# A change to a kernel

A Trainium2 kernel in raw Bass for eight cores. Each change is traced through the code before it is run; then its result is given, and at the end why.

## The inputs

From the reference program:

~~~python
D_MODEL = 1024
BATCH = 2
SEQ = 8192
DEPTH = 1
GRID_W = 64
D_MIX = D_MODEL
D_ATT = D_MIX // 2
D_HG = D_MIX - D_ATT
ATT_HEADS = 8
ATT_HEAD_DIM = D_ATT // ATT_HEADS
HG_HEADS = 4
HG_HEAD_DIM = D_HG // HG_HEADS
WIN_ROWS_MAX = 8
WIN_COLS = 16
Q_BLOCK_W = 16
K_BLOCK_W = 32
HG_CHUNK = 64
IN_WIDTHS = (D_ATT, D_ATT, D_ATT, D_ATT, D_HG, D_HG, D_HG, D_HG, D_HG)
D_IN = sum(IN_WIDTHS)
LN_EPS = 1e-5
RMS_EPS = 1e-6
DEEPNORM_ALPHA = (2.0 * DEPTH) ** 0.25
DEEPNORM_BETA = (8.0 * DEPTH) ** -0.25
def setup_inputs(seed: int = 0) -> dict:
    key = jax.random.key(seed)
    ks = jax.random.split(key, 12)
    x = jax.random.normal(ks[0], (BATCH, SEQ, D_MODEL), jnp.float32)
    col_scale = np.ones((D_IN,), np.float32)
    off = np.cumsum((0,) + IN_WIDTHS)
    col_scale[off[2]:off[3]] = DEEPNORM_BETA
    col_scale[off[7]:off[8]] = DEEPNORM_BETA
    w_in = jax.random.normal(ks[1], (DEPTH, D_MODEL, D_IN), jnp.float32) * (D_MODEL ** -0.5) * jnp.asarray(col_scale)
    b_in = 0.02 * jax.random.normal(ks[2], (DEPTH, D_IN), jnp.float32)
    rpb = 0.1 * jax.random.normal(ks[3], (DEPTH, ATT_HEADS, 2 * WIN_ROWS_MAX - 1, 2 * WIN_COLS - 1), jnp.float32)
    lb_fwd_logits = 0.5 * jax.random.normal(ks[4], (DEPTH + 1, D_HG), jnp.float32)
    lb_bwd_logits = 0.5 * jax.random.normal(ks[5], (DEPTH + 1, D_HG), jnp.float32)
    hg_norm_gain = 1.0 + 0.02 * jax.random.normal(ks[6], (DEPTH, D_HG), jnp.float32)
    w_out = jax.random.normal(ks[7], (DEPTH, D_MIX, D_MODEL), jnp.float32) * (D_MIX ** -0.5) * DEEPNORM_BETA
    b_out = 0.02 * jax.random.normal(ks[8], (DEPTH, D_MODEL), jnp.float32)
    ln_gain = 1.0 + 0.02 * jax.random.normal(ks[9], (DEPTH, D_MODEL), jnp.float32)
    ln_bias = 0.02 * jax.random.normal(ks[10], (DEPTH, D_MODEL), jnp.float32)
    return {"x": x, "w_in": w_in, "b_in": b_in, "rpb": rpb,
            "lb_fwd_logits": lb_fwd_logits, "lb_bwd_logits": lb_bwd_logits,
            "hg_norm_gain": hg_norm_gain, "w_out": w_out, "b_out": b_out,
            "ln_gain": ln_gain, "ln_bias": ln_bias}
~~~

## The kernel

This version passes the check below. Parts that the changes do not touch are left out, as marked.

~~~python
import numpy as np
from contextlib import ExitStack
import concourse.bass as bass
import concourse.mybir as mybir
from concourse.bass_utils import run_bass_kernel_spmd
F32 = mybir.dt.float32
BF16 = mybir.dt.bfloat16
U8 = mybir.dt.uint8
AF = mybir.ActivationFunctionType
ALU = mybir.AluOpType
NCORES = 8
SEQ = 8192
DM = 1024
HALO = 512
NLOC = 2048
NTOK = NLOC + 2 * HALO
NT = NTOK // 128
ALPHA = 2.0 ** 0.25
LN_EPS = 1e-5
RMS_EPS = 1e-6
NEG = -30000.0
# ... lines 22 to 28 stand in the diff
JO = (0, 3, 1, 2)
TP = (0, 1, 2, 2)
TYPES = (0, 2, 1)
TW = 896
def kt_w(kt):
    return 16 * (KT_Q[kt][1] - KT_Q[kt][0])
def unit(n):
    d, s = n // 20, n % 20
    gi, h = s // 4, s % 4
    return d, (gi if d == 0 else 5 - gi), h, gi >= 1
def loc(n):
    if n < 0:
        return 0
    return 16 * (n // 20) + max(0, n % 20 - 3)
def build_nc():
    nc = bass.Bass("TRN2", target_bir_lowering=False)
    d_xT = nc.dram_tensor("xT", [DM, NTOK], F32, kind="ExternalInput").ap()
    d_xN = nc.dram_tensor("xN", [NLOC, DM], F32, kind="ExternalInput").ap()
# ... lines 47 to 59 left out
    def A(name, shape, dtype, at=None):
        nb = int(np.prod(shape[1:])) * {F32: 4, BF16: 2, U8: 1}[dtype]
        off = pos[0] if at is None else at
        if at is None:
            pos[0] = off + (nb + 63) // 64 * 64
        assert off + nb <= SIZE, (name, off, nb)
        return nc.alloc_sbuf_tensor_at(name, list(shape), dtype, offset=abase + off)
    PS = nc.alloc_psum_tensor("ps", [128, 2, 512], F32)
    PV = [nc.alloc_psum_tensor(f"pv{i}", [128, 2, 512], F32) for i in range(2)]
    PR = [nc.alloc_psum_tensor(f"pr{i}", [128, 512], F32) for i in range(2)]
    BZ, BQ = PS[:, 0, :], PS[:, 1, :]
    BY = PV[0]
    BT, BA = PV[1][:, 0, :], PV[1][:, 1, :]
    BV, BO = PR[0][:, :], PR[1][:, :]
    def bkv(n):
        return PV[0][:, 0, :] if n < 20 else BV
    CST = A("cst", [128, NCST], F32)
    DER = A("der", [128, 44], F32)
    LBT = A("lbt", [128, 8], F32)
    IDENT = A("ident", [128, 128], BF16)
    ONESF = A("onesf", [128, 128], F32)
    M64 = A("m64", [128, 512], BF16)
    MSK = [A(f"msk{d}", [128, 128], U8) for d in range(2)]
    bvh_at = pos[0]
    BVH = A("bvh", [128, 512], F32)
    BO16 = A("bo16", [1, DM], BF16, at=bvh_at)
    ONES16 = A("ones16", [1, 128], BF16)
    OA = A("oa", [128, 4, NLOC], BF16)
    w_at = pos[0]
    W = [A(f"w{i}", [128, 8, 512], BF16) for i in range(5)]
    LNP = A("lnp", [128, 2 * DM], F32, at=w_at)
    STG = A("stg", [128, 2 * TW], F32, at=w_at + 4 * 8192)
    x_at = pos[0]
    XT = A("xt", [128, 6, 8, 512], BF16)
    ra = pos[0]
    NVX = 40 * 512 + 64
    VX = A("vx", [128, NVX], BF16)
# ... lines 97 to 109 stand in the diff
    X = [A(f"x{i}", [128, 520], F32) for i in range(2)]
    Y1 = [A(f"y{i}", [128, 512], F32) for i in range(2)]
    SIG = [A(f"sig{i}", [128, 512], F32) for i in range(2)]
    KE = [A(f"ke{i}", [128, 512], BF16) for i in range(2)]
    QE = [A(f"qe{i}", [128, 512], BF16) for i in range(2)]
    KET = [A(f"ket{i}", [128, 512], BF16) for i in range(2)]
    at_at = pos[0]
    AT = [[A(f"at{d}{i}", [128, 512], BF16) for i in range(2)] for d in range(2)]
    RS = A("rs", [128, 512], F32, at=at_at)
    S16 = [A(f"s16{i}", [128, 512], BF16) for i in range(2)]
    YR = A("yr", [128, 3, 128], F32)
    YC = A("yc", [128, 4, 128], F32)
    TOT = [[A(f"tot{d}{h}", [128, 41], F32, at=4 * C_ID + 192 * (4 * d + h)) for h in range(4)] for d in range(2)]
    PSM = [A(f"psm{i}", [128, 4], F32) for i in range(2)]
    CM = [A(f"cm{i}", [128, 4], F32) for i in range(2)]
    MV = [A(f"mv{i}", [128, 17], F32) for i in range(2)]
    VH = A("vh", [128, 20, 512], BF16)
    QS = A("qs", [128, 4, 4, 512], BF16)
    of_at = pos[0]
    OF = A("of", [128, 4, 4, 512], F32)
    OH = [A(f"oh{i}", [128, 4, 512], BF16, at=x_at + 4096 * i) for i in range(2)]
    GE = [A(f"ge{i}", [128, 512], F32, at=x_at + 5 * 8192 + 2048 * i) for i in range(2)]
    O32 = [A(f"o32{i}", [128, 512], F32, at=x_at + 5 * 8192 + 4096 + 2048 * i) for i in range(2)]
    LNB = [A(f"lnb{i}", [128, DM], F32, at=(x_at + 4 * 8192 + 4096 * i) if i < 2 else (of_at + 3 * 8192 + 4096 * (i - 2)))
           for i in range(4)]
    win = d_win.rearrange("(k p) c -> p k c", p=128)
    wout = d_wout.rearrange("(k p) c -> p k c", p=128)
    xTv = d_xT.rearrange("(k p) t -> p k t", p=128)
    def cc(i):
        return CST[:, i:i + 1]
    def dc(i):
        return DER[:, i:i + 1]
# ... lines 142 to 148 stand in the diff
             "vsc vto vsu vps vke vqe vat vst vvh vo vad vgt2 voh vr vb vag").split()
    with ExitStack() as es:
        S = {n: es.enter_context(nc.semaphore("s_" + n)) for n in names}
        block = es.enter_context(nc.Block())
        def tab_of(u):
            return 3 * (u // 4) + TP[u % 4]
        def nk_of(u):
            return 0 if u // 4 == 3 else (2 if u % 4 == 3 else 1)
        kbank, qbank, gbank = [(20 + i) % 2 for i in range(5)], [25 % 2], [26 % 2]
        at = 27
        for u in range(15):
            kbank += [(at + i) % 2 for i in range(nk_of(u))]
            at += nk_of(u) + 2
            qbank.append((at - 2) % 2)
            gbank.append((at - 1) % 2)
# ... lines 164 to 175 stand in the diff
                    ins = e.matmul(out, lhsT=lhs(k), rhs=rhs(k), start=(k == 0), stop=(k == 7))
                ins.then_inc(sig, 1)
            e.wait_ge(S["wv"], 32)
            for t in range(20):
# ... lines 180 to 186 stand in the diff
                w = lambda k: W[1][:, k, hp * 128:(hp + 1) * 128]
                if i == 0:
                    for half, (g, c0) in enumerate(((0, 256), (5, 0))):
                        for k in range(8):
                            ins = e.matmul(PR[b][:, half * 256:half * 256 + 256], lhsT=w(k), rhs=XT[:, g, k, c0:c0 + 256],
                                           start=(k == 0), stop=(k == 7))
                    ins.then_inc(S["ak"], 1)
# ... lines 194 to 210 stand in the diff
            e.wait_ge(S["wq"], 16)
            qblk(0)
            def scores(u, i):
                hp, j = u // 4, JO[u % 4]
                c = 0
                for kt in STEPS[i]:
                    q0, w = KT_Q[kt][0] * 16, kt_w(kt)
                    for hh in range(2):
                        ins = e.matmul(PS[:, hh, c:c + w],
                                       lhsT=KX[hp % 2][64 * hh:64 * hh + 64, j, kt * 128:(kt + 1) * 128],
                                       rhs=QT[u % 2][64 * hh:64 * hh + 64, q0:q0 + w], start=True, stop=True)
                    c += w
                ins.then_inc(S["sc"], 1)
            def values(u, i):
                hp, j = u // 4, JO[u % 4]
                e.wait_ge(S[("mula", "mulb", "mulc")[i]], u + 1)
                if i == 0 and u == 0:
                    e.wait_ge(S["vva"], 20)
                    e.wait_ge(S["ipool"], 1)
# ... lines 230 to 236 stand in the diff
                    last = len(STEPS[i]) - 1
                    o = (kt * 4 + j) * 512 + hp * 128
                    for nd in range(2):
                        for hh in range(2):
                            lhs = VX[:, o + 64 * hh:o + 64 * hh + 64] if nd == 0 else VX[:, 40 * 512:]
                            ins = e.matmul(PV[u % 2][64 * hh:64 * hh + 64, nd, q0:q0 + w], lhsT=lhs, rhs=P16[i][:, hh, c:c + w],
                                           start=(i == 0 and x == 0), stop=(i == 2 and x == last), skip_group_check=True,
                                           tile_position=(0, 64 * hh))
                    c += w
                ins.then_inc(S["pv"], 1)
            def first(u):
                e.wait_ge(S["qev"], u + 1)
                if u % 4 == 0:
                    e.wait_ge(S["kev"], 5 * (u // 4 + 1))
                if u > 0:
                    e.wait_ge(S["exc"], u)
                scores(u, 0)
# ... lines 254 to 256 left out
            for u in range(16):
# ... lines 258 to 260 left out
                e.wait_ge(S["exa"], u + 1)
# ... lines 262 to 265 left out
                e.wait_ge(S["exb"], u + 1)
# ... lines 267 to 273 left out
            def zblk(n):
                d, g, h, _ = unit(n)
                if n == 0:
                    e.wait_ge(S["wzf"], 16)
                    e.wait_ge(S["xg0l"], 16)
                    e.wait_ge(S["exc"], 16)
                elif n == 20:
                    e.wait_ge(S["wzb"], 16)
                if n > 0:
                    e.wait_ge(S["ae"], n)
                block8(BZ, lambda k: W[4 if d == 0 else 2][:, k, h * 128:(h + 1) * 128], lambda k: XT[:, g, k, :], S["pz"])
            def qhblk(n):
                d, g, h, _ = unit(n)
                if n == 4:
                    e.wait_ge(S["wqh"], 16)
                    e.wait_ge(S["exc"], 16)
                else:
                    e.wait_ge(S["aqv"], loc(n) - 1)
                block8(BQ, lambda k: W[1][:, k, h * 128:(h + 1) * 128], lambda k: XT[:, g, k, :], S["pq"])
            def vblk(T):
                b = 1 if T in (1, 3) else 0
                if T == 0:
                    e.wait_ge(S["wi"], 16)
# ... lines 297 to 303 stand in the diff
            def ghblk(n):
                d, g, h, _ = unit(n)
                x = loc(n) - 16
                if x == 1:
                    e.wait_ge(S["wgh"], 16)
                    e.wait_ge(S["aqv"], 16)
                else:
                    e.wait_ge(S["vgt2"], x - 1)
                block8(BQ, lambda k: W[3][:, k, h * 128:(h + 1) * 128], lambda k: XT[:, g, k, :], S["pg"])
            def omat(n):
                d, g, h, _ = unit(n)
                x = loc(n)
                e.wait_ge(S["vat"], x)
                e.wait_ge(S["gs"], 2 * x)
                if x == 1:
                    e.wait_ge(S["vvh"], 4)
                elif x <= 17:
                    e.wait_ge(S["aof"], x - 1)
                else:
                    e.wait_ge(S["vo"], x - 17)
                for m in range(4):
                    c = slice(m * 128, m * 128 + 128)
                    e.matmul(BO[:, c], lhsT=VH[:, (g % 5) * 4 + m, h * 128:(h + 1) * 128], rhs=AT[d][n % 2][:, c],
                             start=(m == 0), stop=False, skip_group_check=True)
                    ins = e.matmul(BO[:, c], lhsT=S16[n % 2][:, c], rhs=QE[n % 2][:, c], start=False, stop=(m == 3), skip_group_check=True)
                ins.then_inc(S["pO"], 1)
            def tmat(n):
# ... lines 331 to 337 stand in the diff
                    c = slice(m * 128, m * 128 + 128)
                    ins = e.matmul(BT[:, c], lhsT=KE[n % 2][:, c], rhs=IDENT[:, :], start=True, stop=True)
                ins.then_inc(S["pT"], 1)
                if not local:
                    return
                x = loc(n)
                e.wait_ge(S["vqe"], x)
                if x > 1:
                    e.wait_ge(S["vat"], x - 1)
                if x > 18:
                    e.wait_ge(S["alns"], x - 18)
                for m in range(4):
                    for hf in range(2):
                        ks = slice(m * 128 + 64 * hf, m * 128 + 64 * hf + 64)
                        c = slice(m * 128, m * 128 + 128) if hf == d else ks
                        ins = e.matmul(BA[64 * hf:64 * hf + 64, c], lhsT=KE[n % 2][:, ks], rhs=QE[n % 2][:, c], start=True, stop=True,
                                       tile_position=(0, 64 * hf))
                ins.then_inc(S["pA"], 1)
            def kvmat(n):
# ... lines 357 to 361 left out
                for m in range(4):
                    c = slice(m * 128, m * 128 + 128)
# ... lines 364 to 421 left out
        def _(e):
            e.wait_ge(S["lbs"], 1)
            e.activation(out=LBT[:, :], in_=LBT[:, :], func=AF.Exp, scale=-1.0).then_inc(S["lbe"], 1)
            def table(t, hh):
                if hh == 0:
                    e.wait_ge(S["tab"], 16 * (t + 1))
                e.activation(out=T16[t % 2][:, hh, :], in_=STG[:, hh * TW:(hh + 1) * TW], func=AF.Exp).then_inc(S["tabx"], 1)
            xw = {0: "xg0h", 1: "xg1", 3: "xg2", 5: "xg3", 7: "xg4", 9: "xg5l"}
            for t in range(20):
                kt, a = t // 2, t % 2
                g, c0 = (kt + 1) // 2, 256 * ((kt + 1) % 2)
                if a == 0:
                    if kt in xw:
                        e.wait_ge(S[xw[kt]], 16)
                    if kt >= 3:
                        e.wait_ge(S["av"], 2 * (kt - 2))
                e.activation(out=XS[kt % 3][:, :, a, :].rearrange("p k (r c) -> p k r c", c=32),
                             in_=XT[:, g, :, c0:c0 + 256].rearrange("p k (r c) -> p k r c", c=64)[:, :, :, 32 * a:32 * a + 32],
                             func=AF.Identity).then_inc(S["axs"], 1)
            table(0, 0)
            table(0, 1)
            nk = [0]
            def kevac(hp, i):
                nk[0] += 1
                e.wait_ge(S["ak"], nk[0])
                if i == 0 and hp >= 2:
                    e.wait_ge(S["sc"], 12 * (hp - 1))
                b = kbank[nk[0] - 1]
                def wins(dst, r0, src, nr):
                    for aa in range(2):
                        ins = e.activation(
                            out=dst[:, 2 * aa:2 * aa + 2, r0 * 32:(r0 + nr) * 32].rearrange("p b (r c) -> p b r c", c=32),
                            in_=bass.AP(PR[b], src + 24 * aa, [[512, 128], [8, 2], [64, nr], [1, 32]]), func=AF.Identity, bias=cc(C_KA + hp))
                    return ins
                if i == 0:
                    wins(KX[hp % 2], 0, 0, 4)
                    wins(KX[hp % 2], 36, 256, 4).then_inc(S["kev"], 1)
                else:
                    wins(KX[hp % 2], 4 + 8 * (i - 1), 0, 8).then_inc(S["kev"], 1)
            def qevac(u):
                e.wait_ge(S["aq"], u + 1)
# ... lines 463 to 476 stand in the diff
                if x >= 2:
                    e.wait_ge(S[("mula", "mulb", "mulc")[(x - 2) % 3]], (x - 2) // 3 + 1)
                w = 496 if i == 2 else 464
                e.activation(out=PX[x % 2][:, :, 0:w], in_=PS[:, :, 0:w], func=AF.Exp, scale=0.125).then_inc(S[("exa", "exb", "exc")[i]], 1)
            for i in range(5):
                kevac(0, i)
            qevac(0)
            for u in range(16):
# ... lines 485 to 496 stand in the diff
                    if u > 0:
                        e.wait_ge(S["mulc"], u)
                    table(t + 1, 0)
                pexp(u, 2)
# ... lines 501 to 507 stand in the diff
                x = X[z % 2][:, 1:513]
                e.wait_ge(S["pz"], z + 1)
                if z >= 2:
                    e.wait_ge(S["vke"], z - 1)
                e.activation(out=x, in_=BZ, func=AF.Exp, scale=-1.0, bias=dc(D_NZ + 4 * d + h)).then_inc(S["ae"], 1)
                e.wait_ge(S["ae"], z + 1)
                e.activation(out=x, in_=x, func=AF.Ln, bias=dc(D_ONE)).then_inc(S["al1"], 1)
                e.wait_ge(S["al1"], z + 1)
                e.activation(out=SIG[z % 2][:, :], in_=x, func=AF.Exp, scale=-1.0).then_inc(S["asg"], 1)
                e.wait_ge(S["asg"], z + 1)
                e.activation(out=x, in_=SIG[z % 2][:, :], func=AF.Ln, scale=dc(D_OML + 4 * d + h), bias=dc(D_LB + 4 * d + h)).then_inc(S["alf"], 1)
            def ket(n):
                e.wait_ge(S["pT"], n + 1)
                if n >= 2:
                    e.wait_ge(S["pKV"], n - 1)
                e.activation(out=KET[n % 2][:, :], in_=BT, func=AF.Identity).then_inc(S["aket"], 1)
            def decay(u):
                d, g, h, local = unit(u)
                e.wait_ge(S["vsu"], u + 1)
                e.activation(out=X[u % 2][:, 1:513], in_=Y1[u % 2][:, :], func=AF.Exp, scale=-1.0 if d == 0 else 1.0).then_inc(S["akx"], 1)
                if local:
                    e.wait_ge(S["akx"], u + 1)
                    e.activation(out=Y1[u % 2][:, :], in_=Y1[u % 2][:, :], func=AF.Exp, scale=1.0 if d == 0 else -1.0).then_inc(S["aqx"], 1)
                e.wait_ge(S["vps"], u + 1)
                if u >= 2:
                    e.wait_ge(S["vst"], 4 * (u - 1))
                    if loc(u - 2) > 0:
                        e.wait_ge(S["gs"], 2 * loc(u - 2))
                e.activation(out=CM[u % 2][:, :], in_=PSM[u % 2][:, :], func=AF.Exp).then_inc(S["acm"], 1)
            def ofevac(o):
                _, g, h, _ = unit(o)
                e.wait_ge(S["pO"], loc(o))
                e.activation(out=OF[:, g - 1, h, :], in_=BO, func=AF.Identity).then_inc(S["aof"], 1)
            def qevach(z):
# ... lines 542 to 548 stand in the diff
                e.wait_ge(S["vo"], x)
                if x > 1:
                    e.wait_ge(S["vad"], x - 1)
                else:
                    e.wait_ge(S["pO"], 16)
                e.activation(out=RS[:, :], in_=O32[o % 2][:, :], func=AF.Square).then_inc(S["asq"], 1)
            def ogate(o):
                _, g, h, _ = unit(o)
                x = loc(o) - 16
                e.wait_ge(S["pg"], x)
                if x > 2:
                    e.wait_ge(S["voh"], x - 2)
                e.activation(out=GE[o % 2][:, :], in_=BQ, func=AF.Exp, scale=-1.0, bias=dc(D_NG + h)).then_inc(S["age"], 1)
                e.wait_ge(S["age"], x)
                e.activation(out=GE[o % 2][:, :], in_=GE[o % 2][:, :], func=AF.Ln, bias=dc(D_ONE)).then_inc(S["agl"], 1)
            def meansq(o):
                x = loc(o) - 16
                e.wait_ge(S["pSS"], x)
                e.activation(out=RS[:, :], in_=BA, func=AF.Ln, scale=1.0 / 128.0, bias=dc(D_RE)).then_inc(S["alns"], 1)
            def oscale(o):
                x = loc(o) - 16
                e.wait_ge(S["vad"], x)
                e.activation(out=GE[o % 2][:, :], in_=GE[o % 2][:, :], func=AF.Exp, scale=-1.0).then_inc(S["ags"], 1)
            def moments(k):
                v = MV[k % 2]
                e.wait_ge(S["vag"], k + 1)
                e.activation(out=v[:, 14:15], in_=v[:, 13:14], func=AF.Ln, bias=dc(D_LE)).then_inc(S["alnv"], 1)
                e.activation(out=v[:, 16:17], in_=v[:, 12:13], func=AF.Identity, scale=-1.0).then_inc(S["amn"], 1)
                e.wait_ge(S["alnv"], k + 1)
                e.activation(out=v[:, 14:15], in_=v[:, 14:15], func=AF.Exp, scale=-0.5).then_inc(S["arsv"], 1)
                e.wait_ge(S["arsv"], k + 1)
                e.wait_ge(S["amn"], k + 1)
                e.activation(out=v[:, 15:16], in_=v[:, 16:17], func=AF.Identity, scale=v[:, 14:15]).then_inc(S["anm"], 1)
            def rnorm(k):
                v = MV[k % 2]
                e.wait_ge(S["anm"], k + 1)
                e.activation(out=LNB[k % 4][:, :], in_=LNB[k % 4][:, :], func=AF.Identity, scale=v[:, 14:15], bias=v[:, 15:16]).then_inc(S["arn"], 1)
# ... lines 586 to 591 stand in the diff
                    decay(u)
                if o >= 0 and unit(o)[3]:
                    ofevac(o)
                if z < 20 and unit(z)[3]:
                    qevach(z)
            for n in range(20, 46):
                z, u, o, k = n + 2, n + 1, n - 1, n - 30
                bo = 20 <= o < 40 and unit(o)[3]
                if z < 40:
                    fgate(z)
                if n < 40:
                    ket(n)
                if o == 19:
                    ofevac(o)
                if bo:
                    square(o)
                if u < 40:
# ... lines 609 to 618 left out
                    oscale(o)
        @block.vector
        def _(e):
            e.memset(ONES16[:, :], 1.0)
            e.memset(ONESF[:, :], 1.0)
            e.memset(DER[:, D_ONE:D_ONE + 1], 1.0)
            e.memset(DER[:, D_RE:D_RE + 1], RMS_EPS)
            e.memset(DER[:, D_LE:D_LE + 1], LN_EPS)
            e.memset(M64[:, :], 1.0).then_inc(S["ini"], 1)
            e.wait_ge(S["ini"], 1)
            e.memset(M64[:, :].rearrange("p (s c) -> p s c", c=64)[:, :, 0:1], 0.0).then_inc(S["ini"], 1)
            e.wait_ge(S["cst"], 16)
            for d in range(2):
                a = C_LB + 8 * d
                ins = e.tensor_tensor(out=LBT[:, 4 * d:4 * d + 4], in0=CST[:, a:a + 4], in1=CST[:, a + 4:a + 8], op=ALU.subtract)
            ins.then_inc(S["lbs"], 1)
            e.tensor_copy(out=IDENT[:, :], in_=CST[:, C_ID:C_ID + 128])
# ... lines 636 to 642 stand in the diff
            e.reciprocal(out=DER[:, D_LB:D_LB + 8], in_=LBT[:, :]).then_inc(S["lb2"], 1)
            e.wait_ge(S["lb2"], 1)
            e.tensor_scalar(out=DER[:, D_NOML:D_NOML + 8], in0=DER[:, D_LB:D_LB + 8], scalar1=-1.0, scalar2=None, op0=ALU.add)
            e.tensor_scalar(out=DER[:, D_OML:D_OML + 8], in0=DER[:, D_LB:D_LB + 8], scalar1=-1.0, scalar2=1.0, op0=ALU.mult,
                            op1=ALU.add).then_inc(S["der"], 1)
            e.wait_ge(S["bva"], 16)
            for t in range(20):
# ... lines 650 to 659 stand in the diff
                e.wait_ge(S[("exa", "exb", "exc")[i]], u + 1)
                if i == 0:
                    e.wait_ge(S["tabx"], 2 * (tab_of(u) + 1))
                if u > 0:
                    e.wait_ge(S["pv"], 3 * (u - 1) + i + 1)
                px, p = PX[x % 2], P16[i]
                sig = S[("mula", "mulb", "mulc")[i]]
                if i < 2:
                    e.tensor_tensor(out=p[:, :, 0:352].rearrange("p h (a c) -> p h a c", a=2),
                                    in0=px[:, :, 0:352].rearrange("p h (a c) -> p h a c", a=2),
                                    in1=tab[:, :, 0:176].unsqueeze(2).broadcast_to([128, 2, 2, 176]), op=ALU.mult)
                    c = 176 + 112 * i
# ... lines 672 to 708 stand in the diff
                    c = 0 if d == 0 else 40
                    ins = e.memset(TOT[d][h][:, c:c + 1], 0.0)
            for i in range(2):
                ins = e.memset(X[i][:, 0:1], 0.0)
            ins.then_inc(S["ini"], 1)
            def vevac(T):
                e.wait_ge(S["pvh"], T + 1)
                if T == 0:
                    e.wait_ge(S["bvh"], 16)
                if T == 20:
                    e.wait_ge(S["pKV"], 4)
                e.scalar_tensor_tensor(out=VH[:, T % 20, :], in0=BVH[:, :], scalar=cc(C_TM + T), in1=PR[1 if T in (1, 3) else 0][:, :],
                                       op0=ALU.mult, op1=ALU.add).then_inc(S["vvh"], 1)
            def scan(n):
                d, g, h, local = unit(n)
                x, y, tt = X[n % 2], Y1[n % 2], TOT[d][h]
                c = 8 * g if d == 0 else 8 * (g - 1)
                if n == 0:
                    e.wait_ge(S["ini"], 4)
                e.wait_ge(S["alf"], n + 1)
                if d == 0:
                    e.tensor_tensor_scan(out=y[:, :], data0=M64[:, :], data1=x[:, 1:513], initial=0.0, op0=ALU.mult, op1=ALU.add).then_inc(S["vsc"], 1)
                else:
                    e.tensor_tensor_scan(out=y[:, :], data0=x[:, 0:512], data1=M64[:, :], initial=0.0, op0=ALU.add, op1=ALU.mult).then_inc(S["vsc"], 1)
# ... lines 733 to 738 left out
                else:
                    t1 = tt[:, c:c + 8]
                    e.tensor_tensor(out=t1, in0=ends, in1=x[:, 1:513].rearrange("p (s c) -> p s c", c=64)[:, :, 63],
                                    op=ALU.add).then_inc(S["vto"], 1)
# ... lines 743 to 748 left out
                e.tensor_tensor(out=PSM[n % 2][:, :], in0=pr[:, :, 0], in1=pr[:, :, 1], op=ALU.add).then_inc(S["vps"], 1)
            def kprod(u):
# ... lines 751 to 755 left out
                e.scalar_tensor_tensor(out=KE[u % 2][:, :], in0=SIG[u % 2][:, :], scalar=1.0, in1=X[u % 2][:, 1:513],
                                       op0=ALU.subtract, op1=ALU.mult).then_inc(S["vke"], 1)
            def qprod(u):
# ... lines 759 to 765 left out
                e.scalar_tensor_tensor(out=QE[u % 2][:, :], in0=QS[:, g - 1, h, :], scalar=dc(D_NOML + 4 * d + h), in1=Y1[u % 2][:, :],
                                       op0=ALU.mult, op1=ALU.mult).then_inc(S["vqe"], 1)
# ... lines 768 to 780 left out
            def state(n):
# ... lines 782 to 786 left out
                for i in range(4):
# ... lines 788 to 798 left out
                    e.scalar_tensor_tensor(out=dst, in0=src, scalar=CM[n % 2][:, m:m + 1], in1=kv, op0=ALU.mult, op1=ALU.add).then_inc(S["vst"], 1)
            def osum(o):
# ... lines 801 to 805 left out
                e.tensor_tensor(out=O32[o % 2][:, :], in0=BO, in1=OF[:, g - 1, h, :], op=ALU.add).then_inc(S["vo"], 1)
            def addlog(o):
# ... lines 808 to 810 left out
                e.scalar_tensor_tensor(out=GE[o % 2][:, :], in0=RS[:, :], scalar=0.5, in1=GE[o % 2][:, :],
                                       op0=ALU.mult, op1=ALU.add).then_inc(S["vad"], 1)
            def ogated(o):
# ... lines 814 to 816 left out
                e.scalar_tensor_tensor(out=GE[o % 2][:, :], in0=BQ, scalar=cc(C_GH + h), in1=GE[o % 2][:, :],
                                       op0=ALU.add, op1=ALU.mult).then_inc(S["vgt2"], 1)
            def oprod(o):
# ... lines 820 to 824 left out
                e.scalar_tensor_tensor(out=OH[(4 - g) % 2][:, h, :], in0=O32[o % 2][:, :], scalar=cc(C_GAIN + h), in1=GE[o % 2][:, :],
                                       op0=ALU.mult, op1=ALU.mult).then_inc(S["voh"], 1)
            def resid(k):
# ... lines 828 to 830 left out
                e.scalar_tensor_tensor(out=b[:, :].rearrange("p (a c) -> p a c", a=2), in0=b[:, :].rearrange("p (a c) -> p a c", a=2), scalar=ALPHA,
                                       in1=BY[:, :, :], op0=ALU.mult, op1=ALU.add).then_inc(S["vr"], 1)
# ... lines 833 to 844 left out
            for n in range(-2, 20):
# ... lines 846 to 856 left out
                else:
                    vevac(2 * n + 4)
                    vevac(2 * n + 5)
                    if n == -1:
                        final(15)
# ... lines 862 to 884 left out
                if n < 40:
                    state(n)
                if bo:
                    ogated(o)
        @block.gpsimd
        def _(e):
            def loadw(slot, src, c0, sig, k0=0, k1=8):
                e.dma_start(out=W[slot][:, k0:k1, :], in_=src[:, k0:k1, c0:c0 + 512]).then_inc(S[sig], 16)
            def loadx(g, c0, c1, sig):
                e.dma_start(out=XT[:, g, :, c0:c1], in_=xTv[:, :, g * 512 + c0:g * 512 + c1]).then_inc(S[sig], 16)
            loadx(0, 256, 512, "xg0h")
            loadw(0, win, 1024, "wv", 0, 4)
            loadw(0, win, 1024, "wv", 4, 8)
            for g in range(1, 5):
                loadx(g, 0, 512, f"xg{g}")
            loadx(5, 0, 256, "xg5l")
            loadw(1, win, 512, "wk")
# ... lines 902 to 916 stand in the diff
                    e.wait_ge(S["ak"], 20)
                    loadw(1, win, 2048, "wqh")
                if u == 13:
                    e.wait_ge(S["tabx"], 24)
                    loadw(4, win, 2560, "wzf")
                if u == 14:
                    e.wait_ge(S["aq"], 16)
                    loadw(2, win, 3072, "wzb")
                    e.wait_ge(S["ag"], 16)
                    loadw(3, win, 4096, "wgh")
                if u == 15:
                    e.wait_ge(S["pv"], 48)
                    for d in range(2):
# ... lines 930 to 938 stand in the diff
                if loc(n - 2) > 0:
                    e.wait_ge(S["pO"], loc(n - 2))
                m0 = 0 if d == 0 else 3
                e.wait_ge(S["vst"], 4 * (n - 4) + 4)
                e.tensor_scalar(out=S16[n % 2][:, m0 * 128:m0 * 128 + 128], in0=YC[:, h, :], scalar1=CM[n % 2][:, m0:m0 + 1],
                                scalar2=None, op0=ALU.mult).then_inc(S["gs"], 1)
            def between(n):
                m1 = 1 - unit(n)[0]
                e.wait_ge(S["vst"], 4 * n + 3)
                e.tensor_tensor(out=S16[n % 2][:, m1 * 128:m1 * 128 + 384].rearrange("p (m c) -> p m c", m=3), in0=YR[:, :, :],
                                in1=CM[n % 2][:, m1:m1 + 3].unsqueeze(2).broadcast_to([128, 3, 128]), op=ALU.mult).then_inc(S["gs"], 1)
            for n in range(0, 46):
                k = n - 30
                local = n < 40 and unit(n)[3]
                if local:
                    carry(n)
                if 0 <= k < 16:
# ... lines 956 to 959 left out
                    e.tensor_tensor(out=b[:, :], in0=b[:, :], in1=LNP[:, 0:DM], op=ALU.mult).then_inc(S["gga"], 1)
# ... lines 961 to 970 left out
                if 0 <= k < 16:
                    e.wait_ge(S["gga"], k + 1)
                    e.tensor_tensor(out=b[:, :], in0=b[:, :], in1=LNP[:, DM:2 * DM], op=ALU.add).then_inc(S["gbi"], 1)
        @block.sync
        def _(e):
            e.dma_start(out=CST[:, :], in_=d_cst[:, :]).then_inc(S["cst"], 16)
# ... lines 977 to 979 left out
            e.wait_ge(S["tabx"], 2)
            e.dma_start(out=STG[:, :], in_=d_tab[1]).then_inc(S["tab"], 16)
            VXv = VX[:, 0:40 * 512].rearrange("p (kt j c) -> p kt j c", j=4, c=512)
            for half in range(2):
                e.wait_ge(S["vva"], 10 * (half + 1))
                ks = slice(5 * half, 5 * half + 5)
# ... lines 986 to 992 left out
            for u in range(16):
                t = tab_of(u)
                if (u == 0 or tab_of(u - 1) != t) and t + 2 < 12:
                    e.wait_ge(S["tabx"], 2 * (t + 2))
# ... lines 997 to 1047 left out
def _prep_inputs(x, w_in, b_in, rpb, lb_fwd_logits, lb_bwd_logits, hg_norm_gain, w_out, b_out, ln_gain, ln_bias):
# ... lines 1049 to 1060 left out
    for c0, v in ((C_QA, b[0:512]), (C_KA, b[512:1024]), (C_GA, b[1536:2048]), (C_QH, b[2048:2560]), (C_Z, b[2560:3072]),
# ... lines 1062 to 1069 left out
    for c in range(NCORES):
# ... lines 1071 to 1078 left out
        in_maps.append({
# ... lines 1080 to 1093 left out
~~~

## The check

Each version is built for the chip and then run in the instruction-level simulator with its race detector on. The run must end, and the outputs must be finite and agree with the reference within bounds. A version can fail by a data race, a semaphore race, a deadlock, NaN or inf, wrong values, a read of memory that it has not written, or a refusal by the build. The simulator fills memory that was never written with NaN and refuses most reads of bytes that still belong to an earlier tile. The race detector takes semaphore waits and drains, with what follows from them, as order. Queue order serves between TensorE's matmuls and transposes, except in the row-tile case below; on another engine it does not order a compute instruction's write after an earlier compute instruction's read, whatever the distance. It also counts as data races, when nothing orders them, two engines on one PSUM bank and 32-partition quadrant, reads included; two matmuls from different row tiles of one tiling mode into one bank and quadrant; and two Pool instructions in which different Q7 cores both read or both write the same 16 partitions, the cores being counted from each operand's start partition. A wait on an engine's compute instruction covers its earlier compute instructions. Most reads of SBUF or PSUM bytes last written under another tensor's name are refused, padding included.

## Change 1, to the kernel above

~~~diff
--- before.py
+++ after.py
@@ -22,7 +22,7 @@
 C_QA, C_KA, C_GA, C_QH, C_Z, C_GH, C_GAIN, C_LB, C_TM = 0, 4, 8, 12, 16, 24, 28, 32, 48
 C_ID, C_MF, C_MB = 72, 200, 328
 NCST = 456
-D_NZ, D_NG, D_HGA, D_LB, D_NOML, D_ONE, D_RE, D_LE, D_OML = 0, 8, 12, 16, 24, 32, 33, 34, 36
+D_NZ, D_NG, D_NGA, D_LB, D_NOML, D_ONE, D_RE, D_LE, D_OML = 0, 8, 12, 16, 24, 32, 33, 34, 36
 KT_Q = {0: (0, 4), 1: (0, 8), 2: (0, 12), 3: (5, 16), 4: (9, 20), 5: (13, 24), 6: (17, 28), 7: (21, 32), 8: (25, 32), 9: (29, 32)}
 STEPS = ((3, 4, 8), (5, 6, 0, 9), (1, 2, 7))
 KC0 = (0, 8, 24, 32)
@@ -97,13 +97,14 @@
     KX = [A(f"kx{i}", [128, 4, 1280], BF16) for i in range(2)]
     QT = [A(f"qt{i}", [128, 512], BF16) for i in range(2)]
     tg_at = pos[0] + 4096
-    TG = [A(f"tg{i}", [128, 512], F32) for i in range(3)]
+    EG = [A(f"eg{i}", [128, 512], F32) for i in range(2)]
+    HG = [A("hg0", [128, 512], F32)]
     T16 = [A(f"t16{i}", [128, 2, TW], BF16) for i in range(2)]
     vt_at = pos[0]
     PX = [A(f"px{i}", [128, 2, 496], F32) for i in range(2)]
     P16 = [A(f"p16{i}", [128, 2, 496], BF16) for i in range(3)]
     RB = [A(f"rb{i}", [128, 512], F32) for i in range(2)]
-    HG = A("hg", [128, 512], F32)
+    HG.append(A("hg1", [128, 512], F32))
     XS = [A(f"xs{i}", [128, 8, 2, 128], BF16, at=vt_at + 4096 * i) for i in range(3)]
     BVA = A("bva", [128, 512], F32, at=tg_at)
     pos[0] = ra
@@ -142,7 +143,7 @@
     names = ("cst bva bvh bout lnp wv wk wq wg wi wqh wzf wzb wgh wo0 wo1 xg0h xg0l xg5l xg5h xg1 xg2 xg3 xg4 "
              "tab vx1 vx2 xn0 xn1 xn2 xn3 so0 so1 so2 so3 "
              "ini ipool der lbe lbs lb1 lb2 "
-             "axs av ak aq ag sc pv kev qev tnh agh exa exb exc tabx vva vgt mula mulb mulc rec fin gpr "
+             "axs av ak aq ag sc pv kev qev aeg vhg exa exb exc tabx vva mula mulb mulc vden vnum aln arc fin "
              "pz pq pvh pg pT pA pKV pO pSS pY "
              "ae al1 alf asg aqv aket akx aqx acm aof asq alns age agl ags alnv arsv amn anm arn "
              "gs gga gbi "
@@ -164,12 +165,12 @@
         @block.tensor
         def _(e):
             nb = [0]
-            rel = [None, None]
+            rel = [(), ()]
             def ring():
                 b = nb[0] % 2
                 nb[0] += 1
-                if rel[b] is not None:
-                    e.wait_ge(*rel[b])
+                for w in rel[b]:
+                    e.wait_ge(*w)
                 return b
             def block8(out, lhs, rhs, sig):
                 for k in range(8):
@@ -180,7 +181,7 @@
                 e.wait_ge(S["axs"], t + 1)
                 b = ring()
                 block8(PR[b][:, :], lambda k: XS[t // 2 % 3][:, k, t % 2, :], lambda k: W[0][:, k, :], S["av"])
-                rel[b] = (S["vva"], t + 1)
+                rel[b] = ((S["vva"], t + 1),)
             nk = [0]
             def kblk(hp, i):
                 b = ring()
@@ -194,17 +195,17 @@
                 else:
                     block8(PR[b][:, :], w, lambda k: XT[:, i, k, :], S["ak"])
                 nk[0] += 1
-                rel[b] = (S["kev"], nk[0])
+                rel[b] = ((S["kev"], nk[0]),)
             def cols(k, j):
                 return XT[:, 1:5, k, :].rearrange("p g (r c) -> p g r c", c=64)[:, :, :, j * 16:(j + 1) * 16]
             def qblk(u):
                 b = ring()
                 block8(PR[b][:, :], lambda k: W[2][:, k, (u // 4) * 128:(u // 4) * 128 + 128], lambda k: cols(k, JO[u % 4]), S["aq"])
-                rel[b] = (S["qev"], u + 1)
+                rel[b] = ((S["qev"], u + 1),)
             def gblk(u):
                 b = ring()
                 block8(PR[b][:, :], lambda k: W[3][:, k, (u // 4) * 128:(u // 4) * 128 + 128], lambda k: cols(k, JO[u % 4]), S["ag"])
-                rel[b] = (S["agh"], u + 1)
+                rel[b] = ((S["vhg"], u + 1),)
             e.wait_ge(S["wk"], 16)
             for i in range(5):
                 kblk(0, i)
@@ -230,7 +231,8 @@
                 if i == 0 and u in (2, 3):
                     e.wait_ge(S["vx1" if u == 2 else "vx2"], 16 * 16)
                 if i == 0 and u >= 2:
-                    e.wait_ge(S["fin"], u - 1)
+                    e.wait_ge(S["vden"], u - 1)
+                    e.wait_ge(S["vnum"], u - 1)
                 c = 0
                 for x, kt in enumerate(STEPS[i]):
                     q0, w = KT_Q[kt][0] * 16, kt_w(kt)
@@ -297,7 +299,8 @@
                 elif T == 20:
                     e.wait_ge(S["xg5h"], 16)
                 if T < 2:
-                    e.wait_ge(*rel[b])
+                    for w in rel[b]:
+                        e.wait_ge(*w)
                 else:
                     e.wait_ge(S["vvh"], T if T > 4 else T - 1)
                 block8(PR[b][:, :], lambda k: XT[:, T // 4, k, (T % 4) * 128:(T % 4) * 128 + 128], lambda k: W[0][:, k, :], S["pvh"])
@@ -331,7 +334,8 @@
                 d, g, h, local = unit(n)
                 e.wait_ge(S["vke"], n + 1)
                 if n == 0:
-                    e.wait_ge(S["fin"], 16)
+                    e.wait_ge(S["vden"], 16)
+                    e.wait_ge(S["vnum"], 16)
                 else:
                     e.wait_ge(S["aket"], n)
                 for m in range(4):
@@ -463,14 +467,16 @@
                 if u >= 2:
                     e.wait_ge(S["sc"], 3 * (u - 1))
                 e.activation(out=QT[u % 2][:, :], in_=PR[qbank[u]][:, :], func=AF.Identity, bias=cc(C_QA + u // 4)).then_inc(S["qev"], 1)
-            def tanh(u):
+            def egate(u):
                 e.wait_ge(S["ag"], u + 1)
-                if u >= 3:
-                    e.wait_ge(S["gpr"], u - 2)
-                e.activation(out=TG[u % 3][:, :], in_=PR[gbank[u]][:, :], func=AF.Tanh, scale=0.5, bias=dc(D_HGA + u // 4)).then_inc(S["tnh"], 1)
-                if u > 0:
-                    e.wait_ge(S["vgt"], u)
-                e.activation(out=HG[:, :], in_=PR[gbank[u]][:, :], func=AF.Identity, scale=0.5, bias=dc(D_HGA + u // 4)).then_inc(S["agh"], 1)
+                if u >= 2:
+                    e.wait_ge(S["vden"], u - 1)
+                e.activation(out=EG[u % 2][:, :], in_=PR[gbank[u]][:, :], func=AF.Exp, scale=-1.0, bias=dc(D_NGA + u // 4)).then_inc(S["aeg"], 1)
+            def invert(u):
+                e.wait_ge(S["vden"], u + 1)
+                e.activation(out=RB[u % 2][:, :], in_=RB[u % 2][:, :], func=AF.Ln).then_inc(S["aln"], 1)
+                e.wait_ge(S["aln"], u + 1)
+                e.activation(out=RB[u % 2][:, :], in_=RB[u % 2][:, :], func=AF.Exp, scale=-1.0).then_inc(S["arc"], 1)
             def pexp(u, i):
                 x = 3 * u + i
                 e.wait_ge(S["sc"], x + 1)
@@ -485,12 +491,14 @@
                 hp, j = u // 4, u % 4
                 pexp(u, 0)
                 if u == 0:
-                    tanh(0)
+                    egate(0)
                 for i in range(nk_of(u)):
                     kevac(hp + 1, j + i)
                 pexp(u, 1)
                 if u < 15:
                     qevac(u + 1)
+                if u > 0:
+                    invert(u - 1)
                 t = tab_of(u)
                 new = (u == 0 or tab_of(u - 1) != t) and t + 1 < 12
                 if new:
@@ -501,7 +509,7 @@
                 if new:
                     table(t + 1, 1)
                 if u < 15:
-                    tanh(u + 1)
+                    egate(u + 1)
             e.wait_ge(S["der"], 1)
             def fgate(z):
                 d, g, h, local = unit(z)
@@ -542,7 +550,7 @@
                 _, g, h, _ = unit(z)
                 e.wait_ge(S["pq"], loc(z))
                 if z == 4:
-                    e.wait_ge(S["gpr"], 16)
+                    e.wait_ge(S["fin"], 16)
                 e.activation(out=QS[:, g - 1, h, :], in_=BQ, func=AF.Identity, bias=cc(C_QH + h)).then_inc(S["aqv"], 1)
             def square(o):
                 x = loc(o) - 16
@@ -586,6 +594,8 @@
             for n in range(-2, 20):
                 z, u, o = n + 2, n + 1, n - 1
                 fgate(z)
+                if z == 0:
+                    invert(15)
                 if n >= 0:
                     ket(n)
                 if u >= 0:
@@ -636,7 +646,7 @@
             e.tensor_copy(out=MSK[0][:, :], in_=CST[:, C_MF:C_MF + 128])
             e.tensor_copy(out=MSK[1][:, :], in_=CST[:, C_MB:C_MB + 128])
             e.tensor_scalar(out=DER[:, D_NZ:D_NZ + 12], in0=CST[:, C_Z:C_Z + 12], scalar1=-1.0, scalar2=None, op0=ALU.mult)
-            e.tensor_scalar(out=DER[:, D_HGA:D_HGA + 4], in0=CST[:, C_GA:C_GA + 4], scalar1=0.5, scalar2=None, op0=ALU.mult).then_inc(S["ini"], 1)
+            e.tensor_scalar(out=DER[:, D_NGA:D_NGA + 4], in0=CST[:, C_GA:C_GA + 4], scalar1=-1.0, scalar2=None, op0=ALU.mult).then_inc(S["ini"], 1)
             e.wait_ge(S["lbe"], 1)
             e.tensor_scalar(out=LBT[:, :], in0=LBT[:, :], scalar1=1.0, scalar2=None, op0=ALU.add).then_inc(S["lb1"], 1)
             e.wait_ge(S["lb1"], 1)
@@ -650,10 +660,14 @@
                 e.wait_ge(S["av"], t + 1)
                 c = (t // 2 * 4 + 3 * (t % 2)) * 512
                 e.tensor_tensor(out=VX[:, c:c + 512], in0=PR[t % 2][:, :], in1=BVA[:, :], op=ALU.add).then_inc(S["vva"], 1)
-            def gate(u):
-                e.wait_ge(S["agh"], u + 1)
-                e.scalar_tensor_tensor(out=TG[u % 3][:, :], in0=TG[u % 3][:, :], scalar=1.0, in1=HG[:, :],
-                                       op0=ALU.add, op1=ALU.mult).then_inc(S["vgt"], 1)
+            def gcopy(u):
+                e.wait_ge(S["aeg"], u + 1)
+                if u == 0:
+                    e.wait_ge(S["vva"], 20)
+                if u >= 2:
+                    e.wait_ge(S["fin"], u - 1)
+                e.tensor_scalar(out=HG[u % 2][:, :], in0=PR[gbank[u]][:, :], scalar1=cc(C_GA + u // 4), scalar2=None,
+                                op0=ALU.add).then_inc(S["vhg"], 1)
             def mult(u, i):
                 x = 3 * u + i
                 tab = T16[tab_of(u) % 2]
@@ -672,37 +686,38 @@
                     e.tensor_tensor(out=p[:, :, 352:464], in0=px[:, :, 352:464], in1=tab[:, :, c:c + 112], op=ALU.mult).then_inc(sig, 1)
                 else:
                     e.tensor_tensor(out=p[:, :, 0:496], in0=px[:, :, 0:496], in1=tab[:, :, 400:896], op=ALU.mult).then_inc(sig, 1)
-            def recip(u, q):
-                if q == 0:
-                    e.wait_ge(S["pv"], 3 * (u + 1))
-                    if u >= 2:
-                        e.wait_ge(S["fin"], u - 1)
-                c = slice(256 * q, 256 * q + 256)
-                e.reciprocal(out=RB[u % 2][:, c], in_=PV[u % 2][:, 1, c]).then_inc(S["rec"], 1)
+            def denom(u):
+                e.wait_ge(S["pv"], 3 * (u + 1))
+                e.wait_ge(S["aeg"], u + 1)
+                if u >= 2:
+                    e.wait_ge(S["fin"], u - 1)
+                e.scalar_tensor_tensor(out=RB[u % 2][:, :], in0=EG[u % 2][:, :], scalar=1.0, in1=PV[u % 2][:, 1, :],
+                                       op0=ALU.add, op1=ALU.mult).then_inc(S["vden"], 1)
+            def numer(u):
+                e.wait_ge(S["vhg"], u + 1)
+                e.tensor_tensor(out=HG[u % 2][:, :], in0=PV[u % 2][:, 0, :], in1=HG[u % 2][:, :], op=ALU.mult).then_inc(S["vnum"], 1)
             def final(u):
                 hp, j = u // 4, JO[u % 4]
-                e.wait_ge(S["gpr"], u + 1)
-                e.wait_ge(S["pv"], 3 * (u + 1))
+                e.wait_ge(S["arc"], u + 1)
+                e.wait_ge(S["vnum"], u + 1)
                 e.tensor_tensor(out=OA[:, hp, :].rearrange("p (r c) -> p r c", c=64)[:, :, 16 * j:16 * j + 16],
-                                in0=PV[u % 2][:, 0, :].rearrange("p (r c) -> p r c", c=16),
+                                in0=HG[u % 2][:, :].rearrange("p (r c) -> p r c", c=16),
                                 in1=RB[u % 2][:, :].rearrange("p (r c) -> p r c", c=16), op=ALU.mult).then_inc(S["fin"], 1)
             for u in range(16):
                 mult(u, 0)
                 if u == 0:
-                    gate(0)
-                if u >= 2:
-                    final(u - 2)
+                    gcopy(0)
                 if u >= 1:
-                    recip(u - 1, 0)
+                    denom(u - 1)
+                    numer(u - 1)
                 mult(u, 1)
+                mult(u, 2)
                 if u >= 1:
-                    recip(u - 1, 1)
-                mult(u, 2)
+                    final(u - 1)
                 if u < 15:
-                    gate(u + 1)
-            final(14)
-            recip(15, 0)
-            recip(15, 1)
+                    gcopy(u + 1)
+            denom(15)
+            numer(15)
             e.wait_ge(S["pv"], 48)
             for d in range(2):
                 for h in range(4):
@@ -902,15 +917,13 @@
             loadw(2, win, 0, "wq")
             loadw(3, win, 1536, "wg")
             e.memset(VX[:, 40 * 512:], 1.0).then_inc(S["ipool"], 1)
-            def grr(u):
-                e.wait_ge(S["rec"], 2 * (u + 1))
-                e.wait_ge(S["vgt"], u + 1)
-                e.tensor_tensor(out=RB[u % 2][:, :], in0=TG[u % 3][:, :], in1=RB[u % 2][:, :], op=ALU.mult).then_inc(S["gpr"], 1)
             for u in range(16):
                 if u == 1:
+                    e.wait_ge(S["pv"], 3)
                     loadx(0, 0, 256, "xg0l")
                     loadx(5, 256, 512, "xg5h")
                 if u == 2:
+                    e.wait_ge(S["pv"], 6)
                     e.wait_ge(S["av"], 20)
                     loadw(0, win, 3584, "wi")
                 if u == 11:
@@ -930,9 +943,6 @@
                         for i in range(2):
                             ins = e.memset(AT[d][i][:, :], 0.0)
                     ins.then_inc(S["ipool"], 1)
-                if u < 15:
-                    grr(u)
-            grr(15)
             def carry(n):
                 d, g, h, _ = unit(n)
                 e.wait_ge(S["acm"], n + 1)
~~~

### Trace

1. The hunks, in order.
- Constants: `D_HGA` becomes `D_NGA`, DER columns 12 to 15.
- Layout: `TG[0..2]` becomes `EG[0..1]` plus `HG[0]`; the single `HG` after RB becomes `HG[1]`.
- Names: tnh, agh, vgt, rec, gpr go; aeg, vhg, vden, vnum, aln, arc come.
- PE: `rel` holds tuples of waits; the gate bank is released by vhg; PV reuse waits vden and vnum; `tmat(0)` likewise.
- Act: `tanh` becomes `egate`; `invert` is new; `qevach(4)` waits fin 16; `invert(15)` follows `fgate(0)`.
- DVE: `D_NGA` is -b; `gcopy`, `denom`, `numer` replace `gate` and `recip`; `final` reads HG and RB; the loop is reordered.
- Pool: `grr` goes; pv 3 and pv 6 waits come.

2. Arithmetic. The old value was (tanh(y/2)+1)·(y/2)·num/den, which is y·sigmoid(y)·num/den. Now EG = exp(-(g+b)), RB = (EG+1)·den, then Ln and Exp with scale -1 give 1/((1+e^-y)·den). HG = (g+b)·num, and `final` multiplies the two. It is the same function. y is of order one, so exp does not overflow, and den is a positive sum, so Ln is defined. `D_NGA` is scaled by -1.0 from `C_GA`, matching `scale=-1.0`.

3. Layout, in bytes from `ra`. VX 0 to 41088, KX to 61568, QT to 63616, EG to 67712, HG[0] to 69760, T16 to 76928, PX to 84864, P16 to 90816, RB to 94912, HG[1] to 96960. The total is as before. BVA at `tg_at` = +4096 was TG[2] and now is HG[0]. XS ends at 76928+12288 = 89216, short of RB and HG[1].

4. Does `gcopy(0)` overwrite BVA too early, or does a reader of HG[0] see BVA's bytes? `if u == 0: e.wait_ge(S["vva"], 20)` waits for the last BVA read, and `gcopy` writes all 512 columns before `numer(0)` reads them. Closed.

5. Is DER's new column ready for `egate(0)`? The write precedes the twenty vva instructions on DVE. PE's first K blocks wait vva 19 and 20 through `rel`, and Act's `kevac` waits ak before `egate(0)`. The chain holds.

6. The gate bank has two readers, Act then DVE. Could they meet on PR[gbank]? `gcopy` starts with `e.wait_ge(S["aeg"], u + 1)`, so DVE's read follows Act's. The next PE writer waits `(S["vhg"], u + 1)`, which carries aeg with it. `vblk` for T < 2 takes the same tuples. No same-bank overlap.

7. Buffer reuse, by trip.
- u=0: `egate(0)`, `gcopy(0)`, then at the end of DVE trip 0 `gcopy(1)`; HG[1] is fresh.
- u=1: `denom(0)` (pv 3, aeg 1), `numer(0)` (vhg 1), `final(0)` (arc 1, vnum 1), then `gcopy(2)` waits fin 1 before rewriting HG[0].
- u=8: `denom(7)` waits pv 24, aeg 8, and fin 6, so `final(5)`, the last reader of RB[1], is done. `egate(9)` waits vden 8, so `denom(7)`, the last reader of EG[1], is done. `gcopy(9)` waits fin 8, so `final(7)` is done.
- u=15: `final(14)` comes in the loop, then `denom(15)`, `numer(15)`; `final(15)` stays at n = -1.

`numer` has no pv wait, but `denom(u)` just before it on DVE has waited 3(u+1). `invert` reads after vden, waits aln between its in-place steps, and `final` waits arc. Every step has its edge.

8. PV reuse. `values(u,0)` for u ≥ 2 waits vden and vnum at u-1, which are `denom(u-2)` and `numer(u-2)`, the only PV readers now. `final` reads no PSUM. `tmat(0)` waits both at 16 before BT in PV[1]; both PV[0] and PV[1] are then read out. Each new DVE instruction has one PSUM tensor input at most (`denom` PV plane 1, `numer` plane 0, `gcopy` PR), which the Trainium skill's PSUM page requires.

9. Deadlock: can the new edge from PE to DVE close a cycle? In trip u, PE may wait vhg u+1 for a block in `gblk(u)`'s bank. `gcopy(u)` ends DVE trip u-1. It needs aeg u+1 (end of Act trip u-1), exc u, and `final(u-2)`, hence arc u-1 from `invert(u-2)` in Act trip u-1, hence `denom(u-2)` with pv 3(u-1), the values of unit u-2. The values calls for u-2 must precede those of u-1 by the pv counts. Everything else belongs to trip u-1.

10. A second cycle: Act's `pexp(u,2)` now follows `invert(u-1)`, which needs pv 3u from `values(u-1,2)`. PE's loop body is partly left out, so whether `values(u-1,2)` stands before the wait on exc u+1 in `first(u+1)` is not printed. The old DVE order already put a pv 3u wait before `mult(u,1)`, so `values(u-1,2)` had to come before `values(u,1)`. An exc u+1 wait ahead of it would need the previous unit's last values to be issued after the next unit's scores start. Nothing printed shows this. `values(u-1,2)` itself needs only mulc u, from DVE trip u-1. No cycle is shown.

11. End of the phase. Act does `fgate(0)`, which needs pz 1 and hence exc 16, then `invert(15)`, which needs vden 16. DVE posts that before its n loop. At n = -1, `final(15)` waits arc 16. Its preceding `vevac` calls need pvh from PE, whose `vblk` waits (vvh, the ring tuples) do not include fin. `tmat(0)` now needs less than before. It drains.

12. Second-phase aliases. QS spans 49280 to 65664, over EG[0]; OF spans 65664 to 98432, over EG[1], HG, T16, PX, P16 and RB. The first QS write, `qevach(4)`, waits fin 16, after DVE's last reads of EG, HG and RB, and after Act's own `invert(15)` through arc. OF writes follow on Act. X, Y1, SIG, KE and VH lie below 49280, over VX and KX, and are governed by pv 48 or pz as before. OA readers on PE lose `tmat(0)`'s fin wait, but `omat` waits vat, incremented by a DVE instruction after `final(15)` (its line is left out, but it works on phase-two data), so fin is covered.

13. Pool. The removed `grr` carried rec and vgt waits. The loads left have their own: pv 3 and pv 6 for u = 1 and 2, then av 20, ak 20, tabx 24, aq 16, ag 16, and pv 48 before the AT memset. XT group 0 columns 0 to 255 and group 5 columns 256 to 511 have no phase-one reader in the printed lines. W4 over STG is guarded by tabx 24. None depended on `grr` itself.

14. Semaphores. vden, vnum, vhg and fin come from DVE only; aeg, aln and arc from Act only. All waits are ≥ counts that rise one at a time. The new names are distinct from age, alns and alnv. No printed line still uses a removed name.

15. Weighing. The riskiest new accesses are the double read of PR[gbank] by Act and DVE, closed by the aeg wait and the vhg release, and HG[0] over BVA, closed by vva 20. The remaining doubt is PE's unprinted loop order against `invert(u-1)` ahead of `pexp(u,2)`. The forecast is that the check passes.

Verdict before the run: it passes the check (chance of passing: 87 in 100).

### Result

The version passed the check. It also gave the right result on a Trainium2 chip.

## Why change 1 passed

A near version failed with a data race:

~~~text
PsumBankConflict: PSUM bank conflict (core 0): DVE READ(pr0) and the earlier Activation READ(pr0) both use PSUM bank 6, partitions 0-31, and nothing orders them: the earlier instruction is Activation instruction #38 and engine DVE is only synchronized with Activation instructions through #37.
Prior Instruction I-4469 : ACT Activation out=[dt.float32@eg0_68_set:[[512, 128], [1, 512]]] in=[dt.float32@pr0_set:[[512, 128], [1, 512]], dt.float32@der_44_set+12:[[44, 128], [1, 1]], -1, 0] func=ActivationFunctionType.Exp  update:S[s_aeg]++1
[cut]
~~~

From that version to this one:

~~~diff
--- before.py
+++ after.py
@@ -206,5 +206,5 @@
                 b = ring()
                 block8(PR[b][:, :], lambda k: W[3][:, k, (u // 4) * 128:(u // 4) * 128 + 128], lambda k: cols(k, JO[u % 4]), S["ag"])
-                rel[b] = ((S["aeg"], u + 1), (S["vhg"], u + 1))
+                rel[b] = ((S["vhg"], u + 1),)
             e.wait_ge(S["wk"], 16)
             for i in range(5):
@@ -662,5 +662,5 @@
                 e.tensor_tensor(out=VX[:, c:c + 512], in0=PR[t % 2][:, :], in1=BVA[:, :], op=ALU.add).then_inc(S["vva"], 1)
             def gcopy(u):
-                e.wait_ge(S["ag"], u + 1)
+                e.wait_ge(S["aeg"], u + 1)
                 if u == 0:
                     e.wait_ge(S["vva"], 20)
~~~

The easiest place to break is the gate bank, which now has two readers: `egate` on the Activation engine and `gcopy` on DVE. `gcopy` opens with `e.wait_ge(S["aeg"], u + 1)`, so DVE reads the bank only after the Exp has finished. PE's next block there waits `(S["vhg"], u + 1)`, which then implies the Exp too.

The near version waited only for ag, the matmul. Its message names an Exp into eg0 reading pr0 with the bias at der+12, unordered against a DVE read of pr0. Counting Activation instructions from 1 gives 1 for LBT, 20 for XS, 2 for `table`, 12 in `kevac`, 1 in `qevac(0)`, 1 in `pexp(0, 0)`; #38 is then `egate(0)`. DVE was synchronized through #37, the `pexp(0, 0)` that `mult(0, 0)` waits for. The DVE side is therefore `gcopy(0)`.

The deciding rule is stated by the check and the message, and the Trainium skill's PSUM page agrees: two engines on one bank and quadrant conflict even when both only read. That page measured ScalarE-read against VectorE-read as an error on the chip. The near version on a chip: not run.

The near release list held both aeg and vhg. That protected PE's rewrite, but not the two readers from each other.

The trace in hindsight. The forecast was right. Step 6 decided it: the aeg wait separates the two readers and vhg releases the bank; the near version's message confirms that risk.

Recounted: HG[1] ends at 96960 and OF at 98432; `denom(7)` waits pv 24, aeg 8, fin 6.

Step 10 left open whether `values(u-1,2)` precedes PE's exc wait; its loop lines are left out, and the run settles that no deadlock arises. Step 11's drain and step 12's pz and vat cover also rested partly on left-out lines; the pass settles those for the checker. The correct run on a chip is an observation for that run.

To carry over. When a change gives a PSUM bank a second reader on another engine, check that the second reader waits for the first reader's completion and not just for the matmul; a release list holding both readers' semaphores orders only the next writer.
